# A change to a kernel

A Trainium2 kernel in Tile for eight cores. Each change is traced through the code before it is run; then its result is given, and at the end why.

## The inputs

From the reference program:

~~~python
D_MODEL = 1024
BATCH = 1
SEQ = 512
DEPTH = 1
CHUNK = 64
EPS = 1e-6
A_HEADS = 8
A_HEAD_DIM = 64
A_WIDTH = A_HEADS * A_HEAD_DIM
KV_RANK = 128
IDX_HEADS = 4
IDX_DIM = 64
TOPK_MAX = 256
Q_BLOCK = 128
S5_WIDTH = 512
S5_GROUP = 16
S5_GROUPS = S5_WIDTH // S5_GROUP
S5_STATE = 64
DT_MIN = 0.001
DT_MAX = 0.1
C_HEADS = 4
C_HEAD_DIM = 128
C_WIDTH = C_HEADS * C_HEAD_DIM
C_CONV = 4
D_FF = 2816
FFN_CONV = 3
N_BRANCH = 3
IN_SPLITS = (A_WIDTH, KV_RANK, IDX_HEADS * IDX_DIM, IDX_DIM, IDX_HEADS,
             S5_WIDTH,
             3 * C_WIDTH, C_WIDTH, C_HEADS, C_HEADS,
             N_BRANCH * D_MODEL)
N_IN = (A_WIDTH + KV_RANK + IDX_HEADS * IDX_DIM + IDX_DIM + IDX_HEADS + S5_WIDTH
        + 3 * C_WIDTH + C_WIDTH + 2 * C_HEADS + N_BRANCH * D_MODEL)
kernel_name = 'hybrid_dsa_s5_gdn_encoder'
_first_inputs = setup_float32
_narrow_inputs = setup_float32
~~~

The reference program's inputs, by name, type and shape, before any split over the cores:

~~~text
x: bfloat16 [1, 512, 1024]
attn_norm_g: bfloat16 [1, 1024]
w_in: bfloat16 [1, 1024, 6604]
kv_norm_g: bfloat16 [1, 128]
w_uk: bfloat16 [1, 128, 8, 64]
w_uv: bfloat16 [1, 128, 8, 64]
w_proj_a: bfloat16 [1, 512, 1024]
s5_a_re: bfloat16 [1, 32, 64]
s5_a_im: bfloat16 [1, 32, 64]
s5_log_dt: bfloat16 [1, 32]
s5_b_re: bfloat16 [1, 32, 64, 16]
s5_b_im: bfloat16 [1, 32, 64, 16]
s5_c_re: bfloat16 [1, 32, 16, 64]
s5_c_im: bfloat16 [1, 32, 16, 64]
s5_d: bfloat16 [1, 512]
w_glu: bfloat16 [1, 512, 512]
w_proj_b: bfloat16 [1, 512, 1024]
gdn_conv_w: bfloat16 [1, 4, 1536]
gdn_a_log: bfloat16 [1, 4]
gdn_dt_bias: bfloat16 [1, 4]
gdn_norm_g: bfloat16 [1, 128]
w_proj_c: bfloat16 [1, 512, 1024]
w_out: bfloat16 [1, 1024, 1024]
ffn_norm_g: bfloat16 [1, 1024]
w_up: bfloat16 [1, 1024, 5632]
ffn_conv_w: bfloat16 [1, 3, 5632]
w_down: bfloat16 [1, 2816, 1024]
final_norm_g: bfloat16 [1024]
~~~

## The kernel

This version passes the check below. Parts that the changes do not touch are left out, as marked.

~~~python
import numpy as np
import ml_dtypes
import concourse.bass as bass
import concourse.tile as tile
from concourse import mybir
AF = mybir.ActivationFunctionType
OP = mybir.AluOpType
AX = mybir.AxisListType
BF = mybir.dt.bfloat16
F32 = mybir.dt.float32
I32 = mybir.dt.int32
GROUPS = [list(range(8))]
ALL = ("core_a", "core_b", "hbm")
EPS = 1e-6
NEG = -1.0e30
SEL = -3.0e38
_DBG = None
TAGS = {'x': 'x', 'wout0': 'x', 'dsend': 'x', 'xT': 'xT', 'wout1': 'xT', 'drecv': 'xT', 'xg': 'xg', 'h2a': 'xg', 'wgt': 'wgt', 'wdn': 'wgt', 'whl': 'whl', 'wup': 'whl', 'wik2': 'wik2', 'Pn': 'wik2', 'PTt': 'widx', 'oall': 'wpab', 'wpab': 'wpab', 'hid': 'dgw', 'dgf': 'csel_s', 'gtall': 'xo', 'N_0': 'GB', 'NT_0': 'dm', 'N_1': 'E2', 'PT_2': 'N1T', 'Fm': 'N1', 'FTn': 'PT_0', 'F2T': 'NT_1', 'R': 'wk_', 'W': 'wq_', 'Y': 'wzv', 'x1': 'ci0', 'x1g': 'ci1', 'acc0': 'ct', 'acc1': 'ct2', 'gt': 'tk0', 'eq': 'tk1', 'ysend': 'KT', 'gsnd': 'dgw', 'Z': 'dgw', 'gsend': 'ci0', 'gall': 'kq', 'junk': 'wik2', 'x1r': 'ik', 'acc2': 'attn', 'tg': 'W1', 'yg': 'W2', 'oc': 'W1T', 'sq1': 'W2T', 'h2': 'toep', 'ssg': 'sc0', 'xf': 'rstdB', 'osnd': 'PT_1', 'wt': 'kq', 'warm': 'zs', 'sq1_': 'Bc_', 'Bc': 'Bc_', 'tB': 'tB', 'wt2': 'rr', 'X1': 'th', 'X2': 'fx', 'Gh': 'ct', 'r8': 'ct2', 'osq': 'decay', 'Xn': 'ci1', 'olat': 'E', 'oa': 'N_2', 'Qt': 'N_2', 'junk2': 'junk2', 'ckr': 'ct', 'hx': 'wpab', 'junk3': 'dgw', 'sp': 'wik2', 'spf': 'spf', 'gb': 'dg', 'dg': 'dg'}
def input_shard_spec():
    return {
        "s5_a_re": (None, ALL, None),
        "s5_a_im": (None, ALL, None),
        "s5_log_dt": (None, ALL),
        "s5_b_re": (None, ALL, None, None),
        "s5_b_im": (None, ALL, None, None),
        "s5_c_re": (None, ALL, None, None),
        "s5_c_im": (None, ALL, None, None),
        "s5_d": (None, ALL),
        "w_down": (None, ALL, None),
    }
def dbg(tc, name, ap):
    if _DBG is not None:
        _DBG(tc, name, ap)
def _const_bf():
    i = np.arange(128)
    same64 = (i[:, None] // 64) == (i[None, :] // 64)
    same16 = (i[:, None] // 16) == (i[None, :] // 16)
    ident = np.eye(128)
    U = ((i[:, None] <= i[None, :]) & same64).astype(np.float32)
    maskneg = np.where(same64 & (i[:, None] >= i[None, :]), 0.0, -30000.0)
# ... lines 41 to 65 left out
def _const_core():
    c = np.zeros((8, 128, 260), np.float32)
    for r in range(8):
        m = np.where(np.arange(512) < 64 * (r + 1), 0.0, NEG)
        for h in range(2):
            c[r, 64 * h:64 * h + 64, 0:256] = m[256 * h:256 * h + 256]
            c[r, 64 * h:64 * h + 64, 256 + r // 2] = 1.0
    return c.reshape(1024, 260)
def kernel(tc, ins, outs):
    nc = tc.nc
    out = outs[0]
    V, A, P, T, S = nc.vector, nc.scalar, nc.gpsimd, nc.tensor, nc.sync
# ... lines 78 to 81 left out
    with tc.block(schedule_with_timeline_sim=True):
        with tc.sbuf_pool(name="sb", bufs=1) as sb, tc.sbuf_pool(name="wk", bufs=2) as wk, \
                tc.psum_pool(name="ps", bufs=1) as pp:
            def psb(dtype=F32, shape=(128, 512), tag="o"):
                return pp.tile(list(shape), dtype, name="ps_" + tag, tag=tag, bufs={"g": 3, "o": 4, "l": 1}[tag])
            def psg(dtype=F32, shape=(128, 512)):
                return psb(dtype, shape, "g")
            def st(shape, dtype, name):
                return sb.tile(list(shape), dtype, name=name, tag=TAGS.get(name, name))
            def a2a(dst, src, stream, pat="R p S f -> S p R f"):
                kw = {"repeat": pat} if pat.startswith("R p f") else {"rearrange": pat}
                with tc.collective(replica_groups=GROUPS, shared_outs=[dst], sems=1, stream=stream) as cc:
                    (recv,) = cc.sems
                    inc = cc.remote_dma_broadcast_einops(dst, src, remote_sem=recv, **kw)
                    cc.wait_inc(recv, inc, acquire=[dst])
# ... lines 97 to 134 left out
            def wload(name, off, w, mul=None):
                t = st([128, 8, w], BF, name)
                sl = slice(off, off + w) if mul is None else bass.ds(mul + off, w)
                S.dma_start(out=t[:], in_=w_in[:, sl].rearrange("(k p) c -> p k c", p=128))
                return t
# ... lines 140 to 216 left out
            def rows_to_bcast(col, tag):
                p = psb(tag=tag)
                dg = st([128, 4, 128], F32, "dg")
                P.tensor_tensor(dg[:], identf[:].unsqueeze(1).to_broadcast([128, 4, 128]), col.unsqueeze(2).to_broadcast([128, 4, 128]), op=OP.mult)
                T.matmul(p[:], lhsT=ones_f[:], rhs=dg[:].rearrange("p a b -> p (a b)"), start=True, stop=True)
                return p
            def proj(w, p):
                for k in range(8):
                    T.matmul(p[:], lhsT=w[:, k, :], rhs=xg[:, k, :], start=(k == 0), stop=(k == 7))
                return p
# ... lines 227 to 268 left out
            NL, NR, NC = 9, 17, 81
# ... lines 270 to 315 left out
            rkq = st([128, 8], F32, "rkq")
            def conv_branch(i, w, row):
                V.tensor_tensor(dgw[:, 4 * row:4 * row + 4, :], ident.unsqueeze(1).to_broadcast([128, 4, 128]),
                                smt[:, 17 + 4 * row:21 + 4 * row].unsqueeze(2).to_broadcast([128, 4, 128]), op=OP.mult)
                ci = st([128, 515], BF, "ci%d" % i)
                P.memset(ci[:, 0:3], 0.0)
                p = proj(w, psg())
                (A.copy if i == 0 else V.tensor_copy)(ci[:, 3:515], p[:])
                wi = 64 if i == 2 else 128
                p = psg()
                for j in range(4):
                    lt = dgw[:, 4 * row + j, :] if i < 2 else dgw[:, 4 * row + j, 64:128]
                    T.matmul(p[0:wi, :], lhsT=lt, rhs=ci[:, j:j + 512], start=(j == 0), stop=(j == 3))
                co = st([wi, 512], BF, "co%d" % i)
                A.activation(co[:], p[0:wi, :], AF.Silu, bias=zk[0:wi])
                if i == 2:
                    A.activation(zs[:], ci[0:64, 3:515], AF.Silu, bias=zk[0:64])
                return co
            def norms(i, src_):
                pn_ = psg(F32, (128, 4))
                sq = wk.tile([128, 512], BF, name="sq", tag="t1")
                V.tensor_tensor(sq[:], src_[:], src_[:], op=OP.mult)
                for n in range(4):
                    T.matmul(pn_[:, n:n + 1], lhsT=sq[:, n * 128:(n + 1) * 128], rhs=ones_b[:, 0:1], start=True, stop=True)
                V.tensor_scalar(rkq[:, 4 * i:4 * i + 4], pn_[:], EPS, None, op0=OP.add)
                P.tensor_tensor(rkq[:, 4 * i:4 * i + 4], rkq[:, 4 * i:4 * i + 4], mh4[:, 0:4], op=OP.pow)
                return rkq[:, 4 * i:4 * i + 4]
# ... lines 343 to 374 left out
            for h in range(4):
                for i in range(16):
                    T.matmul(piq[0:64, h * 64:(h + 1) * 64], lhsT=widx[:, i % 8, 128 + h * 64:192 + h * 64],
                             rhs=sp[:, 1, i // 8, i % 8, :], start=(i == 0), stop=(i == 15))
            iq = st([64, 4, 64], F32, "iq")
            A.copy(iq[:].rearrange("p h t -> p (h t)"), piq[0:64, 0:256])
            piw = psb(F32, (128, 4))
            for q in range(2):
                for i in range(16):
                    T.matmul(piw[q * 64:q * 64 + 64, 0:4], lhsT=sp[:, 1, i // 8, i % 8, :],
                             rhs=widx[:, i % 8, 448:452], start=(i == 0), stop=(i == 15))
            iw = st([128, 4], F32, "iw")
            V.tensor_copy(iw[:], piw[:, 0:4])
            sc = [st([128, 256], F32, "sc0"), st([128, 256], F32, "sc1")]
            cur = core[:, 0:256]
            for h in range(4):
                p = psb(F32, (128, 256))
                for q in range(2):
                    T.matmul(p[q * 64:q * 64 + 64, :], lhsT=iq[:, h, :], rhs=ik[:, q * 256:(q + 1) * 256], start=True, stop=True)
                r = wk.tile([128, 256], F32, name="relu", tag="t1")
                A.activation(r[:], p[:], AF.Relu)
                V.scalar_tensor_tensor(sc[h % 2][:], r[:], iw[:, h:h + 1], cur, op0=OP.mult, op1=OP.add)
                cur = sc[h % 2][:]
            dbg(tc, "score", cur)
            vs = conv_branch(2, wzv, 2)
            qs = conv_branch(1, wq_, 0)
            rq = norms(1, qs)
            TWO_PI = 2.0 * np.pi
            C1 = 6.28125
            C2 = float(TWO_PI - C1)
            MAGIC = 12582912.0
            PIC = float(np.pi) * 0.9999999
            thf = th[:].rearrange("p a b -> p (a b)")
            kq = st([128, 4 * NC], F32, "kq")
            rr = st([128, 4 * NC], F32, "rr")
            fx = st([128, 4 * NC], F32, "fx")
            V.tensor_scalar(kq[:], thf, 1.0 / TWO_PI, MAGIC, op0=OP.mult, op1=OP.add)
            V.tensor_scalar(kq[:], kq[:], -MAGIC, None, op0=OP.add)
            V.scalar_tensor_tensor(rr[:], kq[:], -C1, thf, op0=OP.mult, op1=OP.add)
            V.scalar_tensor_tensor(rr[:], kq[:], -C2, rr[:], op0=OP.mult, op1=OP.add)
            V.tensor_scalar(fx[:], rr[:], float(np.pi / 2), -TWO_PI, op0=OP.is_gt, op1=OP.mult)
            V.scalar_tensor_tensor(fx[:], rr[:], float(np.pi / 2), fx[:], op0=OP.add, op1=OP.add)
            V.tensor_scalar(rr[:], rr[:], PIC, -PIC, op0=OP.min, op1=OP.max)
            V.tensor_scalar(fx[:], fx[:], PIC, -PIC, op0=OP.min, op1=OP.max)
            sn = st([128, 4, NC], F32, "sn")
            cs = st([128, 4, NC], F32, "cs")
            A.activation(sn[:].rearrange("p a b -> p (a b)"), rr[:], AF.Sin, bias=zk[:])
            A.activation(cs[:].rearrange("p a b -> p (a b)"), fx[:], AF.Sin, bias=zk[:])
            fs = st([128, 5, 4], F32, "fs")
            bk, bk2, bkg, rqs, qg = [fs[:, i, :] for i in range(5)]
            V.tensor_tensor(bk, beta[:], rk, op=OP.mult)
            V.tensor_tensor(bk2, bk, rk, op=OP.mult)
            V.tensor_tensor(bkg, bk2, eg[:], op=OP.mult)
            V.tensor_scalar(rqs, rq, float(128.0 ** -0.5), None, op0=OP.mult)
            V.tensor_tensor(qg, rqs, eg[:], op=OP.mult)
            pG = psg()
            pQ = psg()
            for n in range(4):
                sl = slice(n * 128, (n + 1) * 128)
                T.matmul(pG[:, sl], lhsT=ks[:, sl], rhs=ks[:, sl], start=True, stop=True)
            GB = st([128, 4, 128], BF, "GB")
            for n in range(4):
                A.activation(GB[:, n, :], pG[:, n * 128:(n + 1) * 128], AF.Copy, scale=bk2[:, n:n + 1])
            N1 = st([128, 4, 128], BF, "N1")
            E = st([128, 4, 128], BF, "E")
            V.tensor_tensor(N1[:], GB[:], dm[:], op=OP.mult)
            V.tensor_tensor(E[:], GB[:], de[:], op=OP.mult)
            def act_scale(o, i, s, _, op0):
                A.activation(o, i, AF.Copy, scale=s)
            def mm4(pairs, add=None):
                p = psg()
                for n in range(4):
                    sl = slice(n * 128, (n + 1) * 128)
                    T.matmul(p[:, sl], lhsT=pairs[0][:, n, :], rhs=pairs[1][:, n, :], start=True, stop=(add is None))
                    if add is not None:
                        T.matmul(p[:, sl], lhsT=ident, rhs=add[:, n, :], start=False, stop=True)
                return p
            def ev(p, name, eng):
                d = st([128, 4, 128], BF, name)
                if eng is A:
                    A.copy(d[:].rearrange("p a b -> p (a b)"), p[:])
                else:
                    V.tensor_copy(d[:].rearrange("p a b -> p (a b)"), p[:])
                return d
            def tp4(src_, name, eng):
                p = psg(BF, (128, 512))
                for n in range(4):
                    T.transpose(p[:, n * 128:(n + 1) * 128], src_(n), ident)
                return ev(p, name, eng)
            N1T = tp4(lambda n: N1[:, n, :], "N1T", V)
            PT = st([128, 4, 128], BF, "PT1")
            V.tensor_tensor(PT[:], N1T[:], ident.unsqueeze(1).to_broadcast([128, 4, 128]), op=OP.add)
            N, NT = N1, N1T
            for lev in range(3):
                pn = mm4((NT, N))
                N2 = ev(pn, "N_%d" % lev, A if lev == 2 else V)
                if lev < 2:
                    pnt = mm4((N, NT))
                    NT2 = ev(pnt, "NT_%d" % lev, A)
                pp_ = mm4((N2, PT), add=PT)
                PT = ev(pp_, "PT_%d" % lev, A)
                N, NT = N2, NT2
            pt4 = psb(BF, (128, 64))
            T.transpose(pt4[:, 0:32], smB[:], ident[0:32, 0:32])
            smb = st([128, 32], F32, "smb")
            V.tensor_copy(smb[:], pt4[:, 0:32])
            g_ffn, g_kv = smb[:, 8:16], smb[:, 16:17]
            R = st([128, 4, 192], BF, "R")
            kd = st([128, 4, 128], BF, "kd")
            pk = psb(BF, (128, 512))
            for n in range(4):
                T.transpose(pk[:, n * 128:(n + 1) * 128], ks[:, n * 128:(n + 1) * 128], ident)
            pv = psb(BF, (128, 512))
            for n in range(4):
                T.transpose(pv[:, n * 64:(n + 1) * 64], vs[:, n * 128:(n + 1) * 128], ident[0:64, 0:64])
            for n in range(4):
                A.activation(R[:, n, 0:64], pv[:, n * 64:(n + 1) * 64], AF.Copy, scale=bk[:, n:n + 1])
                (V.tensor_scalar if n % 2 else act_scale)(R[:, n, 64:192], pk[:, n * 128:(n + 1) * 128], bkg[:, n:n + 1], None, op0=OP.mult)
                A.activation(kd[:, n, :], pk[:, n * 128:(n + 1) * 128], AF.Copy, scale=kdl[:, n:n + 1])
            for n in range(4):
                sl = slice(n * 128, (n + 1) * 128)
                T.matmul(pQ[:, sl], lhsT=qs[:, sl], rhs=ks[:, sl], start=True, stop=True)
            attn = st([128, 4, 128], BF, "attn")
            for n in range(4):
                V.scalar_tensor_tensor(attn[:, n, :], pQ[:, n * 128:(n + 1) * 128], rqs[:, n:n + 1], decay[:, n, :], op0=OP.mult, op1=OP.mult)
            attnT = tp4(lambda n: attn[:, n, :], "attnT", A)
            p = rows_to_bcast(qg, "g")
            qdT = st([128, 512], BF, "qdT")
            V.tensor_tensor(qdT[:], qs[:], p[:], op=OP.mult)
            pF = mm4((PT, E))
            Fm = ev(pF, "Fm", A)
            pFT = mm4((E, PT))
            FTn = st([128, 4, 128], BF, "FTn")
            V.tensor_scalar(FTn[:].rearrange("p a b -> p (a b)"), pFT[:], -1.0, None, op0=OP.mult)
            pF2 = mm4((Fm, FTn))
            F2T = st([128, 4, 128], BF, "F2T")
            A.activation(F2T[:].rearrange("p a b -> p (a b)"), pF2[:], AF.Copy, scale=-1.0)
            def mm192(lt, rhs, name, add=False):
                d = st([128, 4, 192], BF, name)
                for hh in range(2):
                    p = psg(F32, (128, 384))
                    for n in (0, 1):
                        nn = hh * 2 + n
# ... lines 518 to 526 left out
            Y = mm192(PT, R, "Y")
            Z = mm192(F2T, Y, "Z", add=True)
            W = mm192(FTn, Z, "W", add=True)
# ... lines 530 to 550 left out
            for n in range(8):
                j, h = n // 2, n % 2
                hs = slice(64 * h, 64 * h + 64)
                if n < 7:
                    pS = psg(F32, (128, 64))
                    T.matmul(pS[:], lhsT=kd[hs, j, :], rhs=W[hs, j, 0:64], start=True, stop=(n == 0))
                    if n > 0:
                        T.matmul(pS[:], lhsT=Xn[:, h * 4 + j, :], rhs=Sb[:], start=False, stop=True)
                    Sf2 = wk.tile([128, 64], F32, name="Sf")
                    Sb2 = wk.tile([128, 64], BF, name="Sb")
# ... lines 561 to 566 left out
                if n > 0:
                    T.matmul(pO[0:64, n * 64:(n + 1) * 64], lhsT=Sb[:], rhs=Qt[:, n * 64:(n + 1) * 64], start=True, stop=False)
                T.matmul(pO[0:64, n * 64:(n + 1) * 64], lhsT=W[:, j, 0:64], rhs=attnT[:, j, 64 * h:64 * h + 64], start=(n == 0), stop=True)
                if n < 7:
                    Sf, Sb = Sf2, Sb2
            gsend = st([64, 8, 2, 64], BF, "gsend")
            osq = st([64, 512], BF, "osq")
            A.activation(osq[:], pO[0:64, :], AF.Square)
            V.scalar_tensor_tensor(gsend[:, :, 0, :], pO[0:64, :].rearrange("p (a b) -> p a b", a=8), smb[0:64, 17:18], zs[:].rearrange("p (a b) -> p a b", a=8), op0=OP.mult, op1=OP.mult)
            p = psg()
            T.matmul(p[0:64, :], lhsT=ones_b[0:64, 0:64], rhs=osq[:], start=True, stop=True)
            A.copy(gsend[:, :, 1, :], p[0:64, :].rearrange("p (a b) -> p a b", a=8))
            dbg(tc, "gsend", gsend[:])
            pck = psb()
            for n in range(4):
                for k in range(8):
                    T.matmul(pck[:, n * 128:(n + 1) * 128], lhsT=xg[:, k, n * 128:(n + 1) * 128], rhs=widx[:, k, 0:128], start=(k == 0), stop=(k == 7))
            ckr = st([128, 4, 128], F32, "ckr")
            V.tensor_copy(ckr[:].rearrange("p a b -> p (a b)"), pck[:])
            ssc = st([128, 4], F32, "ssc")
            junk2 = st([128, 512], BF, "junk2")
            for n in range(4):
                A.activation(junk2[:, 0:128], ckr[:, n, :], AF.Square, accum_out=ssc[:, n:n + 1])
            rsc = st([128, 4], F32, "rsc")
            P.tensor_scalar(rsc[:], ssc[:], 1.0 / 128, EPS, op0=OP.mult, op1=OP.add)
            P.tensor_tensor(rsc[:], rsc[:], mh4[:, 0:4], op=OP.pow)
            ckv = st([128, 4, 128], BF, "ckv")
            P.tensor_tensor(ckv[:], ckr[:], rsc[:].unsqueeze(2).to_broadcast([128, 4, 128]), op=OP.mult)
            p = psb(BF, (128, 512))
            for n in range(4):
                T.transpose(p[:, n * 128:(n + 1) * 128], ckv[:, n, :], ident)
            ckT = st([128, 512], BF, "ckT")
            A.copy(ckT[:], p[:])
# ... lines 600 to 604 left out
            p = psb(BF, (64, 128))
            T.transpose(p[:], wuk[:], ident)
            wukT = st([64, 128], BF, "wukT")
            A.copy(wukT[:], p[:])
            gk8 = st([128, 1], F32, "gk8")
            P.tensor_scalar(gk8[:], g_kv, 0.125, None, op0=OP.mult)
            p = psb()
            T.matmul(p[:], lhsT=wukT[:], rhs=qaT[:], start=True, stop=True)
            qsend = st([128, 512], BF, "qsend")
            A.activation(qsend[:], p[:], AF.Copy, scale=gk8[:])
            qlat = st([128, 8, 64], BF, "qlat")
            a2a(qlat[:], qsend[:].rearrange("p (s f) -> p s f", s=8), "q")
            sgn = st([128, 2], F32, "sgn")
            P.memset(sgn[0:64, 0:1], 1.0)
            P.memset(sgn[64:128, 0:1], -1.0)
            P.memset(sgn[0:64, 1:2], -1.0)
            P.memset(sgn[64:128, 1:2], 1.0)
            AR = st([128, 4, NR], F32, "AR")
            AI = st([128, 4, NR], F32, "AI")
            P.tensor_tensor(AR[:], mg[:], cs[:, :, 0:NR], op=OP.mult)
            P.tensor_tensor(AI[:], mg[:], sn[:, :, 0:NR], op=OP.mult)
            f4 = st([128, 8, 4], F32, "f4")
            den, nre, fre, fim, tt = [f4[:, i, :] for i in range(5)]
            V.tensor_tensor(den, a_re, a_re, op=OP.mult)
            V.tensor_tensor(tt, a_im, a_im, op=OP.mult)
            V.tensor_tensor(den, den, tt, op=OP.add)
# ... lines 631 to 639 left out
            V.tensor_tensor(fim, fim, tt, op=OP.subtract)
            V.scalar_tensor_tensor(fim, fim, sgn[:, 1:2], den, op0=OP.mult, op1=OP.mult)
            Bc = st([128, 4, 16], F32, "Bc")
            Bs = st([128, 4, 16], F32, "Bs")
            tB = st([128, 4, 16], F32, "tB")
            freB = fre.unsqueeze(2).to_broadcast([128, 4, 16])
            fimB = fim.unsqueeze(2).to_broadcast([128, 4, 16])
            P.tensor_tensor(Bc[:], br[:], freB, op=OP.mult)
            P.tensor_tensor(tB[:], bi[:], fimB, op=OP.mult)
            P.tensor_tensor(Bc[:], Bc[:], tB[:], op=OP.add)
            P.tensor_tensor(Bs[:], bi[:], freB, op=OP.mult)
            P.tensor_tensor(tB[:], br[:], fimB, op=OP.mult)
            P.tensor_tensor(Bs[:], Bs[:], tB[:], op=OP.subtract)
            Bcb = st([128, 4, 16], BF, "Bcb")
            P.tensor_copy(Bcb[:], Bc[:])
            AIs = st([128, 4, 8], F32, "AIs")
            P.tensor_scalar(AIs[:], AI[:, :, NL:NR], sgn[:, 1:2], None, op0=OP.mult)
            Bsg = st([128, 4, 16], F32, "Bsg")
            P.tensor_scalar(Bsg[:], Bs[:], sgn[:, 0:1], None, op0=OP.mult)
            pc = psb(BF, (128, 512))
            for q in range(2):
                T.transpose(pc[:, q * 64:(q + 1) * 64], cn[:, q].rearrange("p a b -> p (a b)"), ident[0:64, 0:64])
            K12 = st([128, 2, 4, 16], F32, "K12")
            V.tensor_scalar(K12[:, 0].rearrange("p a b -> p (a b)"), pc[:, 0:64], sgn[:, 0:1], None, op0=OP.mult)
            V.tensor_copy(K12[:, 1].rearrange("p a b -> p (a b)"), pc[:, 64:128])
            CA = st([128, 4, NL, 16], BF, "CA")
            CQ = st([128, 4, 8, 16], BF, "CQ")
            ct = st([128, 4, NL, 16], F32, "ct")
            ct2 = st([128, 4, NL, 16], F32, "ct2")
            def b4(t, lo, hi, ax):
                sh = [128, 4, hi - lo, 16]
                return t[:, :, lo:hi].unsqueeze(3).to_broadcast(sh)
            def m4(t, w):
                return t.unsqueeze(2).to_broadcast([128, 4, w, 16])
            P.tensor_tensor(ct[:], b4(AR, 0, 9, 0), m4(K12[:, 0], 9), op=OP.mult)
            P.tensor_tensor(ct2[:], b4(AI, 0, 9, 0), m4(K12[:, 1], 9), op=OP.mult)
            P.tensor_tensor(CA[:], ct[:], ct2[:], op=OP.subtract)
            W1 = st([128, 4, 8, 16], BF, "W1")
            W2 = st([128, 4, 8, 16], BF, "W2")
            wt = st([128, 4, 8, 16], F32, "wt")
            wt2 = st([128, 4, 8, 16], F32, "wt2")
            P.tensor_tensor(wt[:], b4(AR, NL, NR, 0), m4(Bc[:], 8), op=OP.mult)
            P.tensor_tensor(wt2[:], b4(AIs, 0, 8, 0), m4(Bs[:], 8), op=OP.mult)
            P.tensor_tensor(W1[:], wt[:], wt2[:], op=OP.add)
            P.tensor_tensor(wt[:], b4(AR, NL, NR, 0), m4(Bsg[:], 8), op=OP.mult)
            P.tensor_tensor(wt2[:], b4(AI, NL, NR, 0), m4(Bc[:], 8), op=OP.mult)
            P.tensor_tensor(W2[:], wt[:], wt2[:], op=OP.add)
            P.tensor_tensor(wt[:], b4(AR, 1, 9, 0), m4(K12[:, 1], 8), op=OP.mult)
            P.tensor_tensor(wt2[:], b4(AI, 1, 9, 0), m4(K12[:, 0], 8), op=OP.mult)
            P.tensor_tensor(wt[:], wt[:], wt2[:], op=OP.add)
            A.activation(CQ[:], wt[:], AF.Copy, scale=-1.0)
            Wt = []
            for dst, nm in ((W1, "W1T"), (W2, "W2T")):
                p = psb(BF, (128, 512))
                for g in range(4):
                    T.transpose(p[:, g * 128:(g + 1) * 128], dst[:, g].rearrange("p a b -> p (a b)"), ident)
                d = st([128, 4, 128], BF, nm)
                A.copy(d[:].rearrange("p a b -> p (a b)"), p[:])
                Wt.append(d)
            p = psb()
            for g in range(4):
                T.matmul(p[0:16, g * 128:(g + 1) * 128], lhsT=Bcb[:, g, :], rhs=CA[:, g, 0:8, :].rearrange("p a b -> p (a b)"), start=True, stop=True)
            KT = st([16, 4, 128], BF, "KT")
            A.copy(KT[:].rearrange("p a b -> p (a b)"), p[0:16, :])
            toep = st([128, 4, 128], BF, "toep")
            P.memset(toep[:], 0.0)
            for l in range(8):
                S.dma_start(out=toep[16 * l:16 * l + 16, :, 16 * l:128], in_=KT[:, :, 0:128 - 16 * l])
            pU = psb()
            for g in range(4):
                for l in range(8):
                    T.matmul(pU[:, g * 64:(g + 1) * 64], lhsT=zsel[64:128, g, 112 - 16 * l:240 - 16 * l], rhs=uT[64:128, l, :], start=(l == 0), stop=(l == 7))
            Uc = st([128, 4, 64], BF, "Uc")
            A.copy(Uc[:].rearrange("p a b -> p (a b)"), pU[:, 0:256])
            pX = psb()
            for q in range(2):
                for g in range(4):
                    T.matmul(pX[:, (q * 4 + g) * 64:(q * 4 + g + 1) * 64], lhsT=Wt[q][:, g, :], rhs=Uc[:, g, :], start=True, stop=True)
            X1 = st([128, 4, 64], F32, "X1")
            X2 = st([128, 4, 64], F32, "X2")
            pXv = pX[:].rearrange("p (q g c) -> p q g c", q=2, g=4)
            V.tensor_tensor(X1[:], pXv[:, 0], cs[:, :, NR:], op=OP.mult)
            V.tensor_tensor(X2[:], pXv[:, 1], sn[:, :, NR:], op=OP.mult)
            V.tensor_tensor(X1[:], X1[:], X2[:], op=OP.add)
            r8 = st([128, 4, 64], F32, "r8")
            P.tensor_copy(r8[:], mg[:, :, 8:9].to_broadcast([128, 4, 64]))
            P.memset(r8[:, :, 0:1], 0.0)
            Gh = st([128, 4, 64], F32, "Gh")
            V.tensor_tensor_scan(Gh[:].rearrange("p a b -> p (a b)"), r8[:].rearrange("p a b -> p (a b)"), X1[:].rearrange("p a b -> p (a b)"), 0.0, op0=OP.mult, op1=OP.add)
            Pp = st([128, 4, 64], BF, "Pp")
            Qp = st([128, 4, 64], BF, "Qp")
# ... lines 731 to 754 left out
            yall = yall_[64:128]
            a2a(yall, ysend[:].rearrange("p (s f) -> p s f", s=8), "y")
            src_ = cur
            w2 = [st([128, 256], F32, "tk0"), st([128, 256], F32, "tk1")]
            L = st([128, 128], F32, "L")
            Lx = st([128, 128], F32, "Lx")
# ... lines 761 to 768 left out
            V.tensor_tensor(lm[:, 0:127], L[:, 0:127], Lx[:, 126::-1], op=OP.min)
            th1 = st([128, 8], F32, "th1")
            V.tensor_reduce(th1[:, 0:1], lm[:, 0:127], axis=AX.X, op=OP.max)
            V.scalar_tensor_tensor(th1[:, 1:2], th1[:, 0:1], L[:, 127:128], Lx[:, 127:128], op0=OP.max, op1=OP.max)
            thr = th1[:, 1:2]
            gt = st([128, 256], F32, "gt")
            eq = st([128, 256], F32, "eq")
            V.tensor_scalar(gt[:], cur, thr, 0.0, op0=OP.is_gt, op1=OP.add, accum_out=th1[:, 2:3])
            V.tensor_scalar(eq[:], cur, thr, 0.0, op0=OP.is_equal, op1=OP.add, accum_out=th1[:, 3:4])
            pcn = psb(F32, (128, 8))
            T.matmul(pcn[:, 0:2], lhsT=pairf, rhs=th1[:, 2:4], start=True, stop=True)
            V.scalar_tensor_tensor(th1[:, 4:5], pcn[:, 1:2], th1[:, 3:4], h1f[:, 0:1], op0=OP.subtract, op1=OP.mult)
            V.scalar_tensor_tensor(th1[:, 5:6], pcn[:, 0:1], -1.0, th1[:, 4:5], op0=OP.mult, op1=OP.subtract)
            V.tensor_scalar(th1[:, 6:7], th1[:, 5:6], 128.0, None, op0=OP.add)
            cum = st([128, 256], F32, "cum")
            V.tensor_tensor_scan(cum[:], ones_f[:, 0:1].to_broadcast([128, 256]), eq[:], 0.0, op0=OP.mult, op1=OP.add)
            V.scalar_tensor_tensor(cum[:], cum[:], th1[:, 6:7], eq[:], op0=OP.is_le, op1=OP.mult)
            V.tensor_tensor(gt[:], gt[:], cum[:], op=OP.add)
            bias = st([128, 256], BF, "bias")
            core0 = st([128, 256], F32, "core0")
            P.tensor_scalar(core0[:], core[:, 0:256], NEG, None, op0=OP.add)
            V.scalar_tensor_tensor(bias[:], gt[:], -NEG, core0[:], op0=OP.mult, op1=OP.add)
            dbg(tc, "bias", bias[:])
            gsnd = st([128, 8, 3, 64], BF, "gsnd")
            for b in range(3):
                p = psb()
                for k in range(8):
                    T.matmul(p[:], lhsT=wgt[:, k, b, :], rhs=xg[:, k, :], start=(k == 0), stop=(k == 7))
                A.activation(gsnd[:, :, b, :], p[:].rearrange("p (s f) -> p s f", s=8), AF.Tanh, scale=0.5)
            gtall = st([128, 8, 3, 64], BF, "gtall")
            a2a(gtall[:].rearrange("p r b f -> p r (b f)"), gsnd[:].rearrange("p s b f -> p s (b f)"), "t")
            gall = st([64, 8, 128], BF, "gall")
            a2a(gall[:], gsend[:].rearrange("p s a f -> p s (a f)"), "g")
            wpab = st([128, 8, 1024], BF, "wpab")
            wpcg = st([128, 8, 1024], BF, "wpcg")
            S.dma_start(out=wpcg[64:128, :, 0:512], in_=ins["w_glu"][0].rearrange("(r p) c -> p r c", p=64))
            S.dma_start(out=wpab[0:64], in_=ins["w_proj_b"][0].rearrange("(r p) c -> p r c", p=64))
            S.dma_start(out=wpab[64:128], in_=ins["w_proj_a"][0].rearrange("(r p) c -> p r c", p=64))
            S.dma_start(out=wpcg[0:64], in_=ins["w_proj_c"][0].rearrange("(r p) c -> p r c", p=64))
            wp = [wpab[64:128], wpab[0:64], wpcg[0:64]]
            wglu = wpcg[64:128, :, 0:512]
            wouts = []
            for q in range(2):
                t = st([128, 4, 1024], BF, "wout%d" % q)
                S.dma_start(out=t[:], in_=ins["w_out"][0][q * 512:(q + 1) * 512].rearrange("(k p) c -> p k c", p=128))
                wouts.append(t)
            wup = st([128, 8, 2, 352], BF, "wup")
            for gv in range(2):
                S.dma_start(out=wup[:, :, gv, :], in_=ins["w_up"][0][:, bass.ds(pid * 352 + gv * 2816, 352)].rearrange("(k p) c -> p k c", p=128))
            fgb = st([128, 512], BF, "fgb")
            for q in range(2):
                S.dma_start(out=fgb[q * 64:q * 64 + 64, 0:512], in_=ins["final_norm_g"][q * 512:(q + 1) * 512].unsqueeze(0).partition_broadcast(64))
            wdn = st([128, 3, 1024], BF, "wdn")
            S.dma_start(out=wdn[:, 0:2, :], in_=ins["w_down"][0][0:256].rearrange("(k p) c -> p k c", p=128))
            S.dma_start(out=wdn[0:96, 2, :], in_=ins["w_down"][0][256:352])
            Pn = st([128, 4, 512], BF, "Pn")
            for j in range(4):
                p = psb()
                T.matmul(p[:], lhsT=qlat[:, 2 * j:2 * j + 2, :].rearrange("p a b -> p (a b)"), rhs=ckT[:], start=True, stop=False)
                for q in range(2):
                    T.matmul(p[:, q * 256:(q + 1) * 256], lhsT=pairm[:, q, :], rhs=bias[:], start=False, stop=(q == 1))
                mx = wk.tile([128, 1], F32, name="mx")
                V.tensor_reduce(mx[:], p[:], axis=AX.X, op=OP.max, negate=True)
                sm_ = wk.tile([128, 1], F32, name="smm")
                pe = wk.tile([128, 512], BF, name="pe", tag="t1")
                A.activation(pe[:], p[:], AF.Exp, bias=mx[:], accum_out=sm_[:])
                V.reciprocal(sm_[:], sm_[:])
                V.tensor_scalar(Pn[:, j, :], pe[:], sm_[:], None, op0=OP.mult)
            PTt = st([128, 4, 512], BF, "PTt")
            for kt in range(4):
                p = psb(BF, (128, 512))
                for j in range(4):
                    T.transpose(p[:, j * 128:(j + 1) * 128], Pn[:, j, kt * 128:(kt + 1) * 128], ident)
                if kt % 2 == 0:
                    V.tensor_copy(PTt[:, kt, :], p[:])
                else:
                    A.copy(PTt[:, kt, :], p[:])
            p = psb()
            for kt in range(4):
                T.matmul(p[:], lhsT=ckv[:, kt, :], rhs=PTt[:, kt, :], start=(kt == 0), stop=(kt == 3))
            olat = st([128, 512], BF, "olat")
            A.activation(olat[:], p[:], AF.Copy, scale=g_kv)
            p = psb()
# ... lines 852 to 860 left out
            FT = [(0, 128), (128, 128), (256, 96)]
# ... lines 862 to 872 left out
            for r2 in range(8):
                for r in range(8):
                    T.matmul(p[64:128, r2 * 64:(r2 + 1) * 64], lhsT=wglu[:, r, r2 * 64:(r2 + 1) * 64], rhs=yall[:, r, :], start=(r == 0), stop=(r == 7))
            tg = st([128, 512], BF, "tg")
            A.activation(tg[64:128, :], p[64:128, :], AF.Tanh, scale=0.5)
            yg = st([64, 8, 64], BF, "yg")
            V.scalar_tensor_tensor(yg[:].rearrange("p a b -> p (a b)"), tg[64:128, :], 1.0, yall.rearrange("p a b -> p (a b)"), op0=OP.add, op1=OP.mult)
            acc = [st([128, 8, 64], F32, "acc0"), st([128, 8, 64], F32, "acc1"), st([128, 8, 64], BF, "acc2")]
            def branch(bi_, b, o):
                p = psb()
                for d in range(8):
                    for r in range(8):
                        T.matmul(p[:, d * 64:(d + 1) * 64], lhsT=wp[b][:, r, d * 128:(d + 1) * 128], rhs=o[:, r, :], start=(r == 0), stop=(r == 7))
                if bi_ == 0:
                    V.scalar_tensor_tensor(acc[0][:], gtall[:, :, b, :], 1.0, p[:].rearrange("p (d t) -> p d t", d=8), op0=OP.add, op1=OP.mult)
                    P.tensor_scalar(acc[0][:], acc[0][:], 0.5, None, op0=OP.mult)
                else:
                    t = wk.tile([128, 8, 64], F32, name="mixt", tag="t2")
                    V.scalar_tensor_tensor(t[:], gtall[:, :, b, :], 1.0, p[:].rearrange("p (d t) -> p d t", d=8), op0=OP.add, op1=OP.mult)
                    V.tensor_tensor(acc[bi_][:], acc[bi_ - 1][:], t[:], op=OP.add)
            branch(0, 1, yg)
            branch(1, 0, oa)
            gv4 = gall[:].rearrange("p (h f) (a t) -> p h f a t", f=2, a=2)
            ssg = st([64, 4, 64], F32, "ssg")
            V.tensor_tensor(ssg[:], gv4[:, :, 0, 1, :], gv4[:, :, 1, 1, :], op=OP.add)
            rg = st([64, 4, 64], BF, "rg")
            A.activation(rg[:], ssg[:], AF.Abs_reciprocal_sqrt, scale=1.0 / 128, bias=c_eps[0:64])
            oc = st([64, 8, 64], BF, "oc")
            for f in range(2):
                V.tensor_tensor(oc[:].rearrange("p (h f) t -> p h f t", f=2)[:, :, f, :], gv4[:, :, f, 0, :], rg[:], op=OP.mult)
            dbg(tc, "oc", oc[:])
            dbg(tc, "yg", yg[:])
            branch(2, 2, oc)
            mix = acc[2]
            p = psb()
            for d in range(8):
                for k in range(8):
                    T.matmul(p[:, d * 64:(d + 1) * 64], lhsT=wouts[k // 4][:, k % 4, d * 128:(d + 1) * 128], rhs=mix[:, k, :], start=(k == 0), stop=(k == 7))
            x1 = st([128, 8, 64], F32, "x1")
            V.scalar_tensor_tensor(x1[:], p[:].rearrange("p (a b) -> p a b", a=8), 0.5, xoT[:], op0=OP.mult, op1=OP.add)
            dbg(tc, "x1", x1[:])
            sq1 = st([128, 8, 64], BF, "sq1")
            A.activation(sq1[:], x1[:], AF.Square)
            x1g = st([128, 8, 64], F32, "x1g")
            V.tensor_tensor(x1g[:], x1[:], g_ffn.unsqueeze(2).to_broadcast([128, 8, 64]), op=OP.mult)
            p = psb(F32, (128, 64))
            for k in range(8):
                T.matmul(p[:], lhsT=ones_b[:], rhs=sq1[:, k, :], start=(k == 0), stop=(k == 7))
            rl = st([128, 64], F32, "rl")
            A.activation(rl[:], p[:], AF.Abs_reciprocal_sqrt, scale=1.0 / 1024, bias=c_eps)
# ... lines 923 to 933 left out
            for i, (o, w) in enumerate(FT):
                pcv = []
                for gv in range(2):
# ... lines 937 to 939 left out
                    ci = wk.tile([128, 514], BF, name="fci%d" % gv, tag="fci")
# ... lines 941 to 949 left out
                sg = wk.tile([128, 512], BF, name="sg", tag="t1")
# ... lines 951 to 986 left out
~~~

## The check

Each version is built for the chip and then run in the instruction-level simulator with its race detector on. The run must end, and the outputs must be finite and agree with the reference within bounds. A version can fail by a data race, a semaphore race, a deadlock, NaN or inf, wrong values, a read of memory that it has not written, or a refusal by the build. The simulator fills memory that was never written with NaN and refuses most reads of bytes that still belong to an earlier tile. Tile gives a tile its slot at its first write; tiles of one tag take their slots in the order in which the code first writes them, while other ready work may be reordered; a deadlock over slots is found when the kernel is built.

## Change 1, to the kernel above

~~~diff
--- before.py
+++ after.py
@@ -396,9 +396,6 @@
                 V.scalar_tensor_tensor(sc[h % 2][:], r[:], iw[:, h:h + 1], cur, op0=OP.mult, op1=OP.add)
                 cur = sc[h % 2][:]
             dbg(tc, "score", cur)
-            vs = conv_branch(2, wzv, 2)
-            qs = conv_branch(1, wq_, 0)
-            rq = norms(1, qs)
             TWO_PI = 2.0 * np.pi
             C1 = 6.28125
             C2 = float(TWO_PI - C1)
@@ -425,10 +422,7 @@
             V.tensor_tensor(bk, beta[:], rk, op=OP.mult)
             V.tensor_tensor(bk2, bk, rk, op=OP.mult)
             V.tensor_tensor(bkg, bk2, eg[:], op=OP.mult)
-            V.tensor_scalar(rqs, rq, float(128.0 ** -0.5), None, op0=OP.mult)
-            V.tensor_tensor(qg, rqs, eg[:], op=OP.mult)
             pG = psg()
-            pQ = psg()
             for n in range(4):
                 sl = slice(n * 128, (n + 1) * 128)
                 T.matmul(pG[:, sl], lhsT=ks[:, sl], rhs=ks[:, sl], start=True, stop=True)
@@ -474,6 +468,20 @@
                 pp_ = mm4((N2, PT), add=PT)
                 PT = ev(pp_, "PT_%d" % lev, A)
                 N, NT = N2, NT2
+            vs = conv_branch(2, wzv, 2)
+            qs = conv_branch(1, wq_, 0)
+            rq = norms(1, qs)
+            sgn = st([128, 2], F32, "sgn")
+            P.memset(sgn[0:64, 0:1], 1.0)
+            P.memset(sgn[64:128, 0:1], -1.0)
+            P.memset(sgn[0:64, 1:2], -1.0)
+            P.memset(sgn[64:128, 1:2], 1.0)
+            pc = psb(BF, (128, 512))
+            for q in range(2):
+                T.transpose(pc[:, q * 64:(q + 1) * 64], cn[:, q].rearrange("p a b -> p (a b)"), ident[0:64, 0:64])
+            K12 = st([128, 2, 4, 16], F32, "K12")
+            V.tensor_scalar(K12[:, 0].rearrange("p a b -> p (a b)"), pc[:, 0:64], sgn[:, 0:1], None, op0=OP.mult)
+            V.tensor_copy(K12[:, 1].rearrange("p a b -> p (a b)"), pc[:, 64:128])
             pt4 = psb(BF, (128, 64))
             T.transpose(pt4[:, 0:32], smB[:], ident[0:32, 0:32])
             smb = st([128, 32], F32, "smb")
@@ -491,6 +499,9 @@
                 A.activation(R[:, n, 0:64], pv[:, n * 64:(n + 1) * 64], AF.Copy, scale=bk[:, n:n + 1])
                 (V.tensor_scalar if n % 2 else act_scale)(R[:, n, 64:192], pk[:, n * 128:(n + 1) * 128], bkg[:, n:n + 1], None, op0=OP.mult)
                 A.activation(kd[:, n, :], pk[:, n * 128:(n + 1) * 128], AF.Copy, scale=kdl[:, n:n + 1])
+            V.tensor_scalar(rqs, rq, float(128.0 ** -0.5), None, op0=OP.mult)
+            V.tensor_tensor(qg, rqs, eg[:], op=OP.mult)
+            pQ = psg()
             for n in range(4):
                 sl = slice(n * 128, (n + 1) * 128)
                 T.matmul(pQ[:, sl], lhsT=qs[:, sl], rhs=ks[:, sl], start=True, stop=True)
@@ -577,6 +588,8 @@
             T.matmul(p[0:64, :], lhsT=ones_b[0:64, 0:64], rhs=osq[:], start=True, stop=True)
             A.copy(gsend[:, :, 1, :], p[0:64, :].rearrange("p (a b) -> p a b", a=8))
             dbg(tc, "gsend", gsend[:])
+            gall = st([64, 8, 128], BF, "gall")
+            a2a(gall[:], gsend[:].rearrange("p s a f -> p s (a f)"), "g")
             pck = psb()
             for n in range(4):
                 for k in range(8):
@@ -614,11 +627,6 @@
             A.activation(qsend[:], p[:], AF.Copy, scale=gk8[:])
             qlat = st([128, 8, 64], BF, "qlat")
             a2a(qlat[:], qsend[:].rearrange("p (s f) -> p s f", s=8), "q")
-            sgn = st([128, 2], F32, "sgn")
-            P.memset(sgn[0:64, 0:1], 1.0)
-            P.memset(sgn[64:128, 0:1], -1.0)
-            P.memset(sgn[0:64, 1:2], -1.0)
-            P.memset(sgn[64:128, 1:2], 1.0)
             AR = st([128, 4, NR], F32, "AR")
             AI = st([128, 4, NR], F32, "AI")
             P.tensor_tensor(AR[:], mg[:], cs[:, :, 0:NR], op=OP.mult)
@@ -656,12 +664,6 @@
             P.tensor_scalar(AIs[:], AI[:, :, NL:NR], sgn[:, 1:2], None, op0=OP.mult)
             Bsg = st([128, 4, 16], F32, "Bsg")
             P.tensor_scalar(Bsg[:], Bs[:], sgn[:, 0:1], None, op0=OP.mult)
-            pc = psb(BF, (128, 512))
-            for q in range(2):
-                T.transpose(pc[:, q * 64:(q + 1) * 64], cn[:, q].rearrange("p a b -> p (a b)"), ident[0:64, 0:64])
-            K12 = st([128, 2, 4, 16], F32, "K12")
-            V.tensor_scalar(K12[:, 0].rearrange("p a b -> p (a b)"), pc[:, 0:64], sgn[:, 0:1], None, op0=OP.mult)
-            V.tensor_copy(K12[:, 1].rearrange("p a b -> p (a b)"), pc[:, 64:128])
             CA = st([128, 4, NL, 16], BF, "CA")
             CQ = st([128, 4, 8, 16], BF, "CQ")
             ct = st([128, 4, NL, 16], F32, "ct")
@@ -705,6 +707,14 @@
             P.memset(toep[:], 0.0)
             for l in range(8):
                 S.dma_start(out=toep[16 * l:16 * l + 16, :, 16 * l:128], in_=KT[:, :, 0:128 - 16 * l])
+            gsnd = st([128, 8, 3, 64], BF, "gsnd")
+            for b in range(3):
+                p = psb()
+                for k in range(8):
+                    T.matmul(p[:], lhsT=wgt[:, k, b, :], rhs=xg[:, k, :], start=(k == 0), stop=(k == 7))
+                A.activation(gsnd[:, :, b, :], p[:].rearrange("p (s f) -> p s f", s=8), AF.Tanh, scale=0.5)
+            gtall = st([128, 8, 3, 64], BF, "gtall")
+            a2a(gtall[:].rearrange("p r b f -> p r (b f)"), gsnd[:].rearrange("p s b f -> p s (b f)"), "t")
             pU = psb()
             for g in range(4):
                 for l in range(8):
@@ -775,7 +785,7 @@
             eq = st([128, 256], F32, "eq")
             V.tensor_scalar(gt[:], cur, thr, 0.0, op0=OP.is_gt, op1=OP.add, accum_out=th1[:, 2:3])
             V.tensor_scalar(eq[:], cur, thr, 0.0, op0=OP.is_equal, op1=OP.add, accum_out=th1[:, 3:4])
-            pcn = psb(F32, (128, 8))
+            pcn = psg(F32, (128, 8))
             T.matmul(pcn[:, 0:2], lhsT=pairf, rhs=th1[:, 2:4], start=True, stop=True)
             V.scalar_tensor_tensor(th1[:, 4:5], pcn[:, 1:2], th1[:, 3:4], h1f[:, 0:1], op0=OP.subtract, op1=OP.mult)
             V.scalar_tensor_tensor(th1[:, 5:6], pcn[:, 0:1], -1.0, th1[:, 4:5], op0=OP.mult, op1=OP.subtract)
@@ -789,16 +799,6 @@
             P.tensor_scalar(core0[:], core[:, 0:256], NEG, None, op0=OP.add)
             V.scalar_tensor_tensor(bias[:], gt[:], -NEG, core0[:], op0=OP.mult, op1=OP.add)
             dbg(tc, "bias", bias[:])
-            gsnd = st([128, 8, 3, 64], BF, "gsnd")
-            for b in range(3):
-                p = psb()
-                for k in range(8):
-                    T.matmul(p[:], lhsT=wgt[:, k, b, :], rhs=xg[:, k, :], start=(k == 0), stop=(k == 7))
-                A.activation(gsnd[:, :, b, :], p[:].rearrange("p (s f) -> p s f", s=8), AF.Tanh, scale=0.5)
-            gtall = st([128, 8, 3, 64], BF, "gtall")
-            a2a(gtall[:].rearrange("p r b f -> p r (b f)"), gsnd[:].rearrange("p s b f -> p s (b f)"), "t")
-            gall = st([64, 8, 128], BF, "gall")
-            a2a(gall[:], gsend[:].rearrange("p s a f -> p s (a f)"), "g")
             wpab = st([128, 8, 1024], BF, "wpab")
             wpcg = st([128, 8, 1024], BF, "wpcg")
             S.dma_start(out=wpcg[64:128, :, 0:512], in_=ins["w_glu"][0].rearrange("(r p) c -> p r c", p=64))
@@ -823,7 +823,7 @@
             S.dma_start(out=wdn[0:96, 2, :], in_=ins["w_down"][0][256:352])
             Pn = st([128, 4, 512], BF, "Pn")
             for j in range(4):
-                p = psb()
+                p = psg()
                 T.matmul(p[:], lhsT=qlat[:, 2 * j:2 * j + 2, :].rearrange("p a b -> p (a b)"), rhs=ckT[:], start=True, stop=False)
                 for q in range(2):
                     T.matmul(p[:, q * 256:(q + 1) * 256], lhsT=pairm[:, q, :], rhs=bias[:], start=False, stop=(q == 1))
@@ -896,7 +896,9 @@
             ssg = st([64, 4, 64], F32, "ssg")
             V.tensor_tensor(ssg[:], gv4[:, :, 0, 1, :], gv4[:, :, 1, 1, :], op=OP.add)
             rg = st([64, 4, 64], BF, "rg")
-            A.activation(rg[:], ssg[:], AF.Abs_reciprocal_sqrt, scale=1.0 / 128, bias=c_eps[0:64])
+            eps2 = st([64, 1], F32, "eps2")
+            V.tensor_scalar(eps2[:], Pn[0:64, 3, 0:1], 0.0, EPS, op0=OP.mult, op1=OP.add)
+            A.activation(rg[:], ssg[:], AF.Abs_reciprocal_sqrt, scale=1.0 / 128, bias=eps2[:])
             oc = st([64, 8, 64], BF, "oc")
             for f in range(2):
                 V.tensor_tensor(oc[:].rearrange("p (h f) t -> p h f t", f=2)[:, :, f, :], gv4[:, :, f, 0, :], rg[:], op=OP.mult)
~~~

### Trace

1. The hunks, in order.
- (a) `conv_branch(2)`, `conv_branch(1)` and `norms` leave the place before `TWO_PI`: tags ci2, ci1, co2, co1, t1, PSUM g, `zs`, `rkq`.
- (b) `rqs`, `qg` and `pQ` leave the `bkg` block: `fs`, PSUM g.
- (c) The convolutions, `sgn`, `pc` and `K12` enter after the `lev` loop: PSUM g and o.
- (d) `rqs`, `qg`, `pQ` re-enter before the pQ matmuls.
- (e) `gall` and its exchange "g" enter after `gsend`: tag kq, `st([64, 8, 128], BF)`.
- (f) The old `sgn`, `pc` and `K12` go.
- (g) `gsnd`/`gtall` and exchange "t" enter after `toep`: tags dgw, xo, PSUM o.
- (h) `pcn` goes from o to g; the old `gsnd`, `gtall`, `gall` go.
- (i) The `Pn` scores `p` go from o to g.
- (j) `eps2` [64,1] F32 is new and becomes the bias of `rg`.

2. (a), (c): is anything of the convolutions read before its new place? `qs` is read by pQ and `qdT`, `vs` by `pv`, `zs` by the `gsend` product; all stand later. `dgw` must be finished before Z (tag dgw), and `R`, `Y`, `W` take wk_, wzv, wq_; `Y = mm192(...)` and `W` come after the new calls, so `proj(w, psg())` reads wzv and wq_ first. Closed.

3. (c): `pc` transposes `cn` earlier. The writer of `cn` is in left-out lines; a dependency on it is tracked by Tile wherever the read stands, provided the tile is written above. `sgn` is written by four memsets directly before `K12` reads `sgn[:, 0:1]`. The scalar is a [128,1] F32 operand, and `pc` is the only PSUM tensor input, as the Trainium skill's PSUM page requires of a VectorE instruction. Closed.

4. (b), (d): does any line read `rqs` or `qg` between the old and new places? First readers are the `attn` loop and `rows_to_bcast(qg, "g")`, both below. `bk`, `bk2`, `bkg` remain where they were. In tag g, three slots: at pQ the `pn_` and convolution tiles have finished readers already in the code. Closed.

5. (e): which tiles share `gall`'s slot? `st` uses `TAGS.get(name, name)` in pool `sb`, `bufs=1`. TAGS has `'gall': 'kq'` and `'wt': 'kq'`, plus the angle tile `kq`. Before the change the first writes ran kq, wt, gall. Now they run kq, gall, wt: the exchange stands before `pck`, and `P.tensor_tensor(wt[:], b4(AR, NL, NR, 0), ...)` stands far below. With one slot, `wt` cannot be written until every reader of `gall` has finished.

6. Who reads `gall`, and can those readers run without `wt`? Through `gv4`, the readers are `ssg` and the two lines `V.tensor_tensor(oc[:]..., gv4[:, :, f, 0, :], rg[:], op=OP.mult)`. These write `oc`. TAGS has `'oc': 'W1T'`, again with one slot. `W1T` is first written by `A.copy(d[:]...)` in the `Wt` loop, above `oc`, so `oc` waits for W1T to be written and for its reader, the `pX` matmul with `lhsT=Wt[q][:, g, :]` at q=0.

7. Does W1T need `wt`? It is the transpose of `W1`, and `W1` is written by `P.tensor_tensor(W1[:], wt[:], wt2[:], op=OP.add)`. So: wt waits for gall's release; the release waits for `oc`; `oc` waits for W1T's release; W1T waits for W1; W1 waits for wt. The ring is closed by printed lines only. Reordering ready work gives no exit, since first writes within a tag keep code order.

8. Could an edge be soft? The alternative in which wt takes kq first contradicts the code order. `gall` is really written first by `a2a(gall[:], ...)`, with `gsend` ready before any of the S5 work. The ring holds on every schedule.

9. (g): `gsnd` follows Z in dgw, Z being read by `W = mm192(FTn, Z, ...)`, well above. `gtall` takes xo, whose earlier readers are in left-out lines; not judged.

10. (h), (i): three g slots serve `pcn` and the four `Pn` trips; trip j=3 reuses the slot of j=0, read by `mx` and `pe` by then. [128,512] F32 is 2 KiB, one bank. Nothing blocks.

11. (j): `eps2` is `Pn*0 + EPS`. `Pn[:, 3, :]` is written in trip j=3, values finite, so eps2 equals EPS. A [64,1] F32 SBUF bias for 64 partitions is legal. It delays `rg` behind Pn, which uses `qlat`, `ckT` and `bias`, none from `wt`. It adds no ring of its own.

12. Weighing: one certain fault, the slot ring kq–W1T from moving `gall` above `wt`. It is met while the kernel is built, before any value exists. The expected outcome is a slot deadlock.

Verdict before the run: it deadlocks (chance of passing: 3 in 100).

### Result

The version deadlocked.

~~~text
concourse.bass_interp.DeadlockException: Deadlock detected!
Tile h2a_1900 (needed by I-1902, InstRemoteDMABroadcastHostgenTriggerAnt from kernel.py::93) is waiting for a slot of tag 'xg' of pool 'sb' (bufs=1); all of that tag's slots are held by xg_207.
Tile oall_2094 (needed by I-2096, InstRemoteDMABroadcastHostgenTriggerAnt from kernel.py::93) is waiting for a slot of tag 'wpab' of pool 'sb' (bufs=1); all of that tag's slots are held by wpab_1411.
Tile fci0_1964 (needed by I-1965, InstMemset from kernel.py::943) is waiting for a slot of tag 'fci' of pool 'wk' (bufs=2); all of that tag's slots are held by fci0_1929, fci1_1945.
Tile wdn_1427 (needed by I-1428, InstDMACopy from kernel.py::822) is waiting for a slot of tag 'wgt' of pool 'sb' (bufs=1); all of that tag's slots are held by wgt_174.
Tile drecv_2066 (needed by I-2068, InstRemoteDMABroadcastHostgenTriggerAnt from kernel.py::93) is waiting for a slot of tag 'xT' of pool 'sb' (bufs=1); all of that tag's slots are held by wout1_1419.
Tile wt_1146 (needed by I-1148, InstTensorTensor from kernel.py::683) is waiting for a slot of tag 'kq' of pool 'sb' (bufs=1); all of that tag's slots are held by gall_1016.
If the tiles on a line above must be live at the same time, raise bufs= for their tag or give some of them another tag.
Core 0, ins I-1150, InstTensorTensor from kernel.py::685 deadlocked waiting for instruction I-1148, InstTensorTensor from kernel.py::683 to complete in instruction I-1150
Core 0, ins I-1151, InstTensorTensor from kernel.py::686 deadlocked waiting for instruction I-1148, InstTensorTensor from kernel.py::683 to complete in instruction I-1151
Core 0, ins I-1151, InstTensorTensor from kernel.py::686 deadlocked waiting for instruction I-1150, InstTensorTensor from kernel.py::685 to complete in instruction I-1151
Core 0, ins I-1152, InstTensorTensor from kernel.py::687 deadlocked waiting for instruction I-1150, InstTensorTensor from kernel.py::685 to complete in instruction I-1152
[cut]
~~~

## Trying a fix

Steps 5 to 7 found this fault: wt_1146, first written by I-1148 at line 683, waits for tag kq, held by gall_1016. The ring needs gall in another slot; wzv's last tile, Y, is read before gall's exchange, so its slot serves.

~~~diff
--- before.py
+++ after.py
@@ -17,4 +17,5 @@
 _DBG = None
 TAGS = {'x': 'x', 'wout0': 'x', 'dsend': 'x', 'xT': 'xT', 'wout1': 'xT', 'drecv': 'xT', 'xg': 'xg', 'h2a': 'xg', 'wgt': 'wgt', 'wdn': 'wgt', 'whl': 'whl', 'wup': 'whl', 'wik2': 'wik2', 'Pn': 'wik2', 'PTt': 'widx', 'oall': 'wpab', 'wpab': 'wpab', 'hid': 'dgw', 'dgf': 'csel_s', 'gtall': 'xo', 'N_0': 'GB', 'NT_0': 'dm', 'N_1': 'E2', 'PT_2': 'N1T', 'Fm': 'N1', 'FTn': 'PT_0', 'F2T': 'NT_1', 'R': 'wk_', 'W': 'wq_', 'Y': 'wzv', 'x1': 'ci0', 'x1g': 'ci1', 'acc0': 'ct', 'acc1': 'ct2', 'gt': 'tk0', 'eq': 'tk1', 'ysend': 'KT', 'gsnd': 'dgw', 'Z': 'dgw', 'gsend': 'ci0', 'gall': 'kq', 'junk': 'wik2', 'x1r': 'ik', 'acc2': 'attn', 'tg': 'W1', 'yg': 'W2', 'oc': 'W1T', 'sq1': 'W2T', 'h2': 'toep', 'ssg': 'sc0', 'xf': 'rstdB', 'osnd': 'PT_1', 'wt': 'kq', 'warm': 'zs', 'sq1_': 'Bc_', 'Bc': 'Bc_', 'tB': 'tB', 'wt2': 'rr', 'X1': 'th', 'X2': 'fx', 'Gh': 'ct', 'r8': 'ct2', 'osq': 'decay', 'Xn': 'ci1', 'olat': 'E', 'oa': 'N_2', 'Qt': 'N_2', 'junk2': 'junk2', 'ckr': 'ct', 'hx': 'wpab', 'junk3': 'dgw', 'sp': 'wik2', 'spf': 'spf', 'gb': 'dg', 'dg': 'dg'}
+TAGS['gall'] = 'wzv'
 def input_shard_spec():
     return {
~~~

Tag kq then carries only the angle tile and wt, so wt waits for the angle reads alone. In wzv the order is weight, Y, gall; Z reads Y above the exchange, and no printed tag entry follows. gall takes 2048 bytes per partition, as the weight [128, 8, 128] in BF likely does, so the space total should stay. A hidden fault could lie in the early gtall on tag xo, whose readers are left out. That risk is modest. Chance of passing: 84 in 100.

The patched version passed the check.

The run confirms that gall in tag wzv removes the ring and that no hidden fault shows in the check; the patched version was not run on a chip. The patch cures the fault and keeps both early exchanges; gall's now waits for Y's readers instead of the angle tile's. That the weight lies in tag wzv rests on a left-out line. `'R': 'wk_'` offers a like slot, untried. The try says that the ring needs gall in another slot, which is too strong: another slot for `wt` or for `oc` would also take an edge out of this ring; neither was run. No hunk was tested alone.

## Why change 1 failed

The rule comes from the statement on slots under "The check": a tile gets its slot at its first write, and the tiles of one tag are first written in code order. Before the change gall came last in its slot, so `wt` never waited for a reader of gall, and gall's own wait on `wt` was harmless.

On a chip. The build stops while the instructions are being ordered, so no program exists and nothing reaches a chip.

The trace in hindsight. The forecast was right and by the real cause. Step 5 decided it, and steps 6 and 7 closed the ring. Step 8 is false in "`gsend` ready before any of the S5 work". The angle tiles `sn` and `cs` and, after the change, `K12` are S5 work written above `gsend`; the true fact is that `gsend` stands above the first write of `wt`. Step 6 also miscounts: it speaks of two lines that write `oc`, but the code has one line in a loop of two trips. The finding depends on neither. Step 9 left `xo` unjudged because lines are missing, and step 3 made its claim on `cn` depend on a writer above. The patched version keeps both moved exchanges and the early `K12`, so the doubts on `cn`, `xo`, tag g and `eps2` are settled for the simulator only.

To carry over. When a tile's first write is moved earlier, list the new order of first writes for its tag. Then check whether any reader of the moved tile needs, through its inputs or through the slot of its output, a tile that must wait for the moved tile's slot.
